# A change to a kernel

A Trainium2 kernel in raw Bass. Each change is traced through the code before it is run; then its result is given, and at the end why.

## The inputs

From the reference program:

~~~python
D_MODEL = 1024
BATCH = 1
SEQ = 2048
DEPTH = 1
CHUNK = 64
HEAD_DIM = 64
SB_WIDTH = D_MODEL // 2
N_SB_HEADS = SB_WIDTH // HEAD_DIM
POOL_WINDOWS = (2, 4, 8, 16)
N_POOL_GROUPS = len(POOL_WINDOWS)
POOL_WIDTH = D_MODEL // 2
POOL_GROUP_DIM = POOL_WIDTH // N_POOL_GROUPS
N_BRANCHES = 2
MIX_PROJ_WIDTH = 3 * SB_WIDTH + POOL_WIDTH + N_BRANCHES * D_MODEL
Q_BLOCK = 128
N_EXPERT_GROUPS = 4
EXPERTS_PER_GROUP = 8
N_EXPERTS = N_EXPERT_GROUPS * EXPERTS_PER_GROUP
TOP_K_INNER = 2
D_EXPERT = D_MODEL // 2
MOE_BLOCK = 256
N_MOD = 6
EPS = 1e-6
kernel_name = 'hybrid_stickbreak_pool_hmoe_block'
_drawn_inputs = setup_inputs
def setup_inputs(seed: int = 0) -> dict:
    key = jax.random.key(seed)
    ks = jax.random.split(key, 20)
    f32 = jnp.float32
    def nrm(k, shape, scale):
        return jax.random.normal(k, shape, f32) * scale
    L = DEPTH
    return {
        'x': nrm(ks[0], (BATCH, SEQ, D_MODEL), 1.0),
        'c': nrm(ks[1], (BATCH, D_MODEL), 1.0),
        'norm1_g': 1.0 + nrm(ks[2], (L, D_MODEL), 0.05),
        'norm2_g': 1.0 + nrm(ks[3], (L, D_MODEL), 0.05),
        'w_ada': nrm(ks[4], (L, D_MODEL, N_MOD * D_MODEL), 0.5 * D_MODEL ** -0.5),
        'b_ada': nrm(ks[5], (L, N_MOD * D_MODEL), 0.01),
        'w_in': nrm(ks[6], (L, D_MODEL, MIX_PROJ_WIDTH), D_MODEL ** -0.5),
        'pool_w': nrm(ks[7], (L, N_POOL_GROUPS, POOL_GROUP_DIM, POOL_GROUP_DIM), POOL_GROUP_DIM ** -0.5),
        'pool_scale': 1.0 + nrm(ks[8], (L, POOL_WIDTH), 0.1),
        'w_branch_sb': nrm(ks[9], (L, SB_WIDTH, D_MODEL), SB_WIDTH ** -0.5),
        'w_branch_pool': nrm(ks[10], (L, POOL_WIDTH, D_MODEL), POOL_WIDTH ** -0.5),
        'w_out': nrm(ks[11], (L, D_MODEL, D_MODEL), D_MODEL ** -0.5),
        'w_route_group': nrm(ks[12], (L, D_MODEL, N_EXPERT_GROUPS), D_MODEL ** -0.5),
        'b_route_group': nrm(ks[13], (L, N_EXPERT_GROUPS), 0.01),
        'w_route_expert': nrm(ks[14], (L, N_EXPERT_GROUPS, D_MODEL, EXPERTS_PER_GROUP), D_MODEL ** -0.5),
        'b_route_expert': nrm(ks[15], (L, N_EXPERT_GROUPS, EXPERTS_PER_GROUP), 0.01),
        'w_exp_gate': nrm(ks[16], (L, N_EXPERTS, D_MODEL, D_EXPERT), D_MODEL ** -0.5),
        'w_exp_up': nrm(ks[17], (L, N_EXPERTS, D_MODEL, D_EXPERT), D_MODEL ** -0.5),
        'w_exp_down': nrm(ks[18], (L, N_EXPERTS, D_EXPERT, D_MODEL), D_EXPERT ** -0.5),
        'norm_f_g': 1.0 + nrm(ks[19], (D_MODEL,), 0.05),
    }
def setup_inputs(seed=0):
    import zlib
    import numpy as np
    out = dict(_drawn_inputs(seed))
    spreads = {}
    factors = {'norm1_g': 4.256,
     'norm2_g': 3.151,
     'b_ada': 4.518,
     'pool_scale': 3.355,
     'b_route_group': 8.0,
     'b_route_expert': 8.0}
    for name, (base, spread) in spreads.items():
        noise = np.random.default_rng([zlib.crc32(name.encode()), seed]).standard_normal(out[name].shape)
        drawn = base * np.exp(spread * noise) if base else spread * noise
        out[name] = __import__('jax').numpy.asarray(drawn.astype(out[name].dtype))
    for name, factor in factors.items():
        out[name] = (out[name] * factor).astype(out[name].dtype)
    return out
~~~

## The kernel

This version passes the check below. Parts that the changes do not touch are left out, as marked.

~~~python
from contextlib import ExitStack
import concourse.bass as bass
from concourse import mybir
ALU = mybir.AluOpType
ACT = mybir.ActivationFunctionType
AX_X = mybir.AxisListType.X
F32 = mybir.dt.float32
I32 = mybir.dt.int32
U32 = mybir.dt.uint32
F32R = mybir.dt.float32r
ds = bass.ds
P = 128
SEQ, D = 2048, 1024
KD = D // P
TILES = SEQ // P
BANK = 512
HD = 64
SBW = D // 2
PAIRS = SBW // P
POOLW = D // 2
GROUPS = 4
WINDOWS = (2, 4, 8, 16)
PAD = 16
EPS = 1e-6
EG, EPG = 4, 8
NE = EG * EPG
F = D // 2
KF = F // P
BLOCKS = 2 * SEQ // P + NE
K_OFF, V_OFF, P_OFF, GS_OFF, GP_OFF = SBW, 2 * SBW, 3 * SBW, 3 * SBW + POOLW, 3 * SBW + POOLW + D
class Scope:
    numbers = []
    def __init__(self, nc, stack, tag):
        self.nc, self.stack, self.tag = nc, stack, tag
    def sb(self, name, shape, dt=F32):
        return self.stack.enter_context(self.nc.sbuf_tensor(f"{self.tag}_{name}", shape, dt))
    def ps(self, name, shape, dt=F32):
        return self.stack.enter_context(self.nc.psum_tensor(f"{self.tag}_{name}", shape, dt))
    def sem(self, name):
        handle = self.stack.enter_context(self.nc.semaphore(f"{self.tag}_{name}"))
        self.numbers.append(handle.num)
        return handle
    def sems(self, name, n):
        return [self.sem(f"{name}{k}") for k in range(n)]
# ... lines 45 to 50 left out
        def _(pool):
            pool.sem_clear(range(first, end))
# ... lines 53 to 55 left out
        filled, cut, ints, floats = s.sem("filled"), s.sem("cut"), s.sem("ints"), s.sem("floats")
        iota_i = s.sb("iota_i", [P, P], I32)
        block = stack.enter_context(nc.Block())
# ... lines 59 to 79 left out
def modulation_phase(nc, ins, mod1, mod2, gate2):
    SLOTS_W, N = 3, 6 * D // BANK
    with ExitStack() as stack:
# ... lines 83 to 89 left out
        w_loaded = s.sems("w_loaded", SLOTS_W)
# ... lines 91 to 94 left out
        block = stack.enter_context(nc.Block())
        @block.sync
        def _(sp):
            sp.dma_start(c_col[:], ins["c"][0].rearrange("(p k) -> p k", k=KD)).then_inc(c_loaded, 16)
            sp.dma_start(mod1[:], ins["b_ada"][0:1, 0:2 * D].partition_broadcast(P)).then_inc(b_loaded, 16)
            sp.dma_start(mod2[:], ins["b_ada"][0:1, 2 * D:5 * D].partition_broadcast(P)).then_inc(b_loaded, 16)
            sp.dma_start(gate2[:], ins["b_ada"][0:1, 5 * D:].partition_broadcast(P)).then_inc(b_loaded, 16)
            with sp.Fori(0, N // SLOTS_W) as i:
                for u in range(SLOTS_W):
                    sp.wait_ge(product_done, i * SLOTS_W + u + 1)
                    sp.dma_start(w[:, u], w_ada[:, :, ds(i * (SLOTS_W * BANK) + u * BANK, BANK)]).then_inc(w_loaded[u], 16)
        @block.scalar
        def _(act):
            act.dma_start(g[:, 0], ins["norm1_g"][0:1].partition_broadcast(P)).then_inc(g_loaded, 16)
            act.dma_start(g[:, 1], ins["norm2_g"][0:1].partition_broadcast(P)).then_inc(g_loaded, 16)
            act.wait_ge(c_loaded, 16)
            act.activation(c_sig[:], c_col[:], ACT.Sigmoid).then_inc(sig_done, 1)
        @block.tensor
        def _(pe):
            pe.sem_inc(product_done, SLOTS_W)
            pe.wait_ge(wide_done, KD)
            with pe.Fori(0, N // SLOTS_W) as i:
                for u in range(SLOTS_W):
                    pe.wait_ge(w_loaded[u], i * 16 + 16)
                    pe.wait_ge(added, i * SLOTS_W + u + 1)
                    for k in range(KD):
                        mm = pe.matmul(out[:, u], c_wide[:, k], w[:, u, k], start=(k == 0), stop=(k == KD - 1))
                    mm.then_inc(product_done, 1)
        @block.vector
        def _(dve):
            dve.sem_inc(added, SLOTS_W)
            dve.memset(ones[:], 1.0).then_inc(ones_set, 1)
            dve.wait_ge(sig_done, 1)
            dve.tensor_tensor(c_act[:], c_col[:], c_sig[:], ALU.mult).then_inc(act_done, 1)
            dve.wait_ge(ones_set, 1)
            dve.wait_ge(act_done, 1)
            for k in range(KD):
                dve.tensor_scalar(c_wide[:, k], ones[:], c_act[:, k:k + 1], None, ALU.mult).then_inc(wide_done, 1)
            dve.wait_ge(b_loaded, 48)
            for n in range(N):
                dve.wait_ge(product_done, SLOTS_W + n + 1)
                out_row, at = (mod1, 0) if n * BANK < 2 * D else (mod2, 2 * D) if n * BANK < 5 * D else (gate2, 5 * D)
                part = out_row[:, n * BANK - at:(n + 1) * BANK - at]
                dve.tensor_tensor(part, part, out[:, n % SLOTS_W], ALU.add).then_inc(added, 1)
            dve.wait_ge(added, SLOTS_W + N)
            dve.wait_ge(g_loaded, 32)
# ... lines 141 to 209 stand in the diff
    RING = 3
    steps = []
    for q in range(TILES):
        for k in range(q, TILES, CHUNK):
            steps.append((q, k, min(CHUNK, TILES - k), k == q, k + CHUNK >= TILES))
    N = len(steps)
    PIECES = CHUNKS * KD
    last_step = {q: n for n, (q, _, _, _, last) in enumerate(steps) if last}
    PIECES_AT = (24, 27, 30)
    with ExitStack() as stack:
        s = Scope(nc, stack, "att")
        PARTS = ("high", "low")
        raw = s.sb("raw", [P, KD, P])
        w = [s.sb(f"w_{part}", [P, 3, KD, P], F32R) for part in PARTS]
        piece = [s.sb(f"piece_{part}", [P, RING, BANK], F32R) for part in PARTS]
        q_sides = [s.sb(f"q_sides{h}", [P, SEQ], F32R) for h in range(2)]
        k_twice = [s.sb(f"k_twice{h}", [P, SEQ], F32R) for h in range(2)]
        k_low = s.sb("k_low", [P, SEQ], F32R)
        vT = s.sb("vT", [P, SEQ + 1])
# ... lines 229 to 234 left out
        z = s.ps("z", [P, 4, BANK])
        turned = s.ps("turned", [P, 2, BANK])
        acc = s.ps("acc", [P, 2, BANK])
        banks = ((z[:, 0], z[:, 1], z[:, 2]), (z[:, 3], turned[:, 0], turned[:, 1]))
        w0_loaded, w_high, w_low, v_pad = s.sem("w0_loaded"), s.sem("w_high"), s.sem("w_low"), s.sem("v_pad")
        piece_high, piece_low, piece_used = s.sem("piece_high"), s.sem("piece_low"), s.sem("piece_used")
# ... lines 241 to 243 left out
        turn_done, prodT_done, pv_done = s.sem("turn_done"), s.sem("prodT_done"), s.sem("pv_done")
        o_done, o_stored = s.sem("o_done"), s.sems("o_stored", 2)
        w_in = ins["w_in"][0].rearrange("(k p) n -> p k n", p=P)
        block = stack.enter_context(nc.Block())
        def at(g, n, h):
            return g * (2 * N) + (2 * n + h + 1)
        def side(h, other=False):
            a = HD * (1 - h if other else h)
            return slice(a, a + HD)
# ... lines 253 to 265 left out
        def _(pe):
            pe.sem_inc(piece_used, RING)
            pe.wait_ge(v_pad, 1)
            with pe.Fori(0, PAIRS) as g:
                pe.wait_ge(w_low, g * 3 + 3)
                def turn_dv(c):
# ... lines 272 to 274 left out
                    for t in range(CHUNK):
                        mm = pe.transpose(acc[:, c % 2, t * P:(t + 1) * P], dvT[:, c % 2, t * P:(t + 1) * P], const["ident"][:])
                    mm.then_inc(dv_turned, 1)
                for c in range(CHUNKS):
# ... lines 279 to 281 left out
                    for k in range(KD):
                        n = c * KD + k
                        pe.wait_ge(piece_low, g * PIECES + (n + 1))
                        for j in range(3):
                            for a, b in ((0, 0), (0, 1), (1, 0)):
                                mm = pe.matmul(banks[c % 2][j], w[a][:, j, k], piece[b][:, n % RING],
# ... lines 288 to 402 left out
        def _(dve):
            def low(out, source, high):
                return dve.tensor_tensor(out, source, high.bitcast(F32), ALU.subtract)
# ... lines 406 to 408 left out
            def take(g, c):
                tokens = slice(c * BANK, (c + 1) * BANK)
# ... lines 411 to 428 left out
            for j in range(3):
                dve.wait_ge(w_high, j + 1)
                low(w[1][:, j], raw[:], w[0][:, j]).then_inc(w_low, 1)
            for n in range(RING):
                split_piece(0, n)
            with dve.Fori(0, PAIRS) as g:
                projections(dve, g, split_piece, take)
                step_v(g, CHUNKS - 1)
                dve.wait_ge(dv_turned, g * CHUNKS + CHUNKS)
# ... lines 438 to 441 left out
                for n, (q, k, m, first, last) in enumerate(steps):
# ... lines 443 to 445 left out
                    for h in range(2):
                        dve.wait_ge(stay_done, at(g, n, h))
                        if n >= 2:
                            dve.wait_ge(turn_done, at(g, n - 2, h))
# ... lines 450 to 455 left out
                        dve.tensor_tensor_scan(prod[:, h, n % 2, 0:m * P], stay[:, h, n % 2, 0:m * P], mask, start,
                                               ALU.mult, ALU.max).then_inc(prod_done, 1)
# ... lines 458 to 463 left out
        @block.sync
        def _(sp):
            sp.sem_inc(o_stored[0], 16)
            sp.sem_inc(o_stored[1], 16)
            with sp.Fori(0, PAIRS) as g:
                for q in range(TILES):
                    sp.wait_ge(o_done, g * TILES + (q + 2))
# ... lines 471 to 585 stand in the diff
    with ExitStack() as stack:
        s = Scope(nc, stack, "mix")
        PARTS = ("high", "low")
        raw_g, raw_b = s.sb("raw_g", [P, 2, KD, P]), s.sb("raw_b", [P, 2, KS, P])
        wg = [[s.sb(f"wg{j}_{part}", [P, KD, P], F32R) for part in PARTS] for j in range(2)]
        wb = [[s.sb(f"wb{j}_{part}", [P, KS, P], F32R) for part in PARTS] for j in range(2)]
        o, op = s.sb("o", [P, 2, SBW]), s.sb("op", [P, 2, BANK])
        hTb = [s.sb(f"hT_{part}", [P, KD, BANK], F32R) for part in PARTS]
        oT = [s.sb(f"oT_{part}", [P, KS, BANK], F32R) for part in PARTS]
        opT = [s.sb(f"opT_{part}", [P, KS, BANK], F32R) for part in PARTS]
        gate, part = s.sb("gate", [P, 2, BANK]), s.sb("part", [P, 2, BANK])
        mT = s.sb("mT", [P, BANK])
        gate_ps, branch_ps, turned = s.ps("gate_ps", [P, 2, BANK]), s.ps("branch_ps", [P, 2, BANK]), s.ps("turned", [P, 2, BANK])
        w_loaded, o_loaded, op_loaded, stored = s.sems("w_loaded", 2), s.sems("o_loaded", 2), s.sems("op_loaded", 2), s.sem("stored")
        w_high, wg_low, w_low = s.sem("w_high"), s.sem("wg_low"), s.sem("w_low")
        hT_high, hT_low, oT_high, oT_low = s.sem("hT_high"), s.sem("hT_low"), s.sem("oT_high"), s.sem("oT_low")
        opT_high, opT_low = s.sem("opT_high"), s.sem("opT_low")
        turn_done, gate_mm, branch_mm = s.sem("turn_done"), s.sem("gate_mm"), s.sem("branch_mm")
        gate_done, part_done, mT_done = s.sem("gate_done"), s.sem("part_done"), s.sem("mT_done")
        w_in = ins["w_in"][0].rearrange("(k p) n -> p k n", p=P)
        w_sb = ins["w_branch_sb"][0].rearrange("(k p) n -> p k n", p=P)
        w_pl = ins["w_branch_pool"][0].rearrange("(k p) n -> p k n", p=P)
        block = stack.enter_context(nc.Block())
        @block.sync
        def _(sp):
            with sp.Fori(0, NB) as b:
                with sp.Fori(0, KD) as d:
                    for j, (off, wbr) in enumerate(((GS_OFF, w_sb), (GP_OFF, w_pl))):
                        sp.wait_ge(w_low, b * UNITS + 2 * d + (j + 1))
                        sp.dma_start(raw_g[:, j], w_in[:, :, ds(d * P + off, P)]).then_inc(w_loaded[j], 16)
                        sp.dma_start(raw_b[:, j], wbr[:, :, ds(d * P, P)]).then_inc(w_loaded[j], 16)
        @block.gpsimd
        def _(pool):
            with pool.Fori(0, NB) as b:
                for t in range(TB):
                    pool.wait_ge(turn_done, b * TB + (t + 1))
                    pool.dma_start(o[:, t % 2], o_dram[ds(b * BANK + t * P, P), :]).then_inc(o_loaded[t % 2], 16)
                for k in range(KS):
                    pool.wait_ge(opT_low, b * KS + (k + 1))
                    pool.dma_start(op[:, k % 2], opT_dram[k * P:(k + 1) * P, ds(b * BANK, BANK)]).then_inc(op_loaded[k % 2], 16)
        @block.tensor
        def _(pe):
            def product(to, w, x, blocks, before=None):
                for k in range(blocks):
# ... lines 630 to 633 left out
                    mm = pe.matmul(to, w[1][:, k], x[0][:, k], start=False, stop=(k == blocks - 1))
# ... lines 635 to 650 left out
            def turn(b):
                for t in range(TB):
                    pe.wait_ge(o_loaded[t % 2], b * (8 * TB) + 16 * (t // 2 + 1))
                    if t >= 2:
                        pe.wait_ge(oT_low, b * TB + (t - 1))
                    for k in range(KS):
                        mm = pe.transpose(turned[:, t % 2, k * P:(k + 1) * P], o[:, t % 2, k * P:(k + 1) * P], const["ident"][:])
                    mm.then_inc(turn_done, 1)
# ... lines 659 to 664 left out
        def all_units(eng, split_hT, start, unit, split, finish, hT_before):
            def tokens(b, more):
# ... lines 667 to 713 left out
            def finish(b, d):
                act.wait_ge(mT_done, b * KD + d + 2)
                act.dma_start(mT_dram[ds(d * P, P) if not isinstance(d, int) else slice(d * P, (d + 1) * P), ds(b * BANK, BANK)],
                              mT[:]).then_inc(stored, 16)
# ... lines 718 to 725 left out
            def low(out, source, high, done):
                dve.tensor_tensor(out, source, high.bitcast(F32), ALU.subtract).then_inc(done, 1)
# ... lines 728 to 765 left out
        PARTS = ("high", "low")
# ... lines 767 to 771 left out
        hT = [s.sb(f"hT{u}", [P, KD, P]) for u in range(2)]
        wr = s.sb("wr", [P, KD, EG + NE])
        bias = s.sb("bias", [P, EG + NE])
        junk = s.sb("junk", [P, D])
        ssq, rms, rstd = s.sb("ssq", [P, 2]), s.sb("rms", [P, 2]), s.sb("rstd", [P, 2])
        proj = s.ps("proj", [P, 2, D])
        turned = s.ps("turned", [P, KD * P])
        routed = s.ps("routed", [P, 2, BANK])
        w_loaded, m_loaded, x_loaded, wr_loaded = s.sems("w_loaded", 2), s.sems("m_loaded", 2), s.sems("x_loaded", 2), s.sem("wr_loaded")
        w_high, w_low, m_high, m_low = s.sem("w_high"), s.sem("w_low"), s.sem("m_high"), s.sem("m_low")
        x2_stored, h_stored = s.sems("x2_stored", 2), s.sems("h_stored", 2)
        proj_done, gate_done, x2_done = s.sem("proj_done"), s.sem("gate_done"), s.sem("x2_done")
        ssq_done, rms_done, rstd_done, h_done = s.sem("ssq_done"), s.sem("rms_done"), s.sem("rstd_done"), s.sem("h_done")
        normed, turn_done, hT_done, route_done, logits_done = (s.sem("normed"), s.sem("turn_done"), s.sem("hT_done"),
                                                               s.sem("route_done"), s.sem("logits_done"))
        gate1, shift, scale = mod2[:, 0:D], mod2[:, D:2 * D], mod2[:, 2 * D:3 * D]
        w_out = ins["w_out"][0].rearrange("(k p) n -> p k n", p=P)
        merged = mT_dram.rearrange("(k p) t -> p k t", p=P)
        block = stack.enter_context(nc.Block())
        @block.gpsimd
        def _(pool):
            def load(i, u):
                pool.wait_ge(m_low, 2 * i + (u + 1))
                pool.dma_start(raw_m[:, u], merged[:, :, ds(i * (2 * P) + u * P, P)]).then_inc(m_loaded[u], 16)
                pool.wait_ge(normed, 2 * i + (u + 1))
                pool.wait_ge(x2_stored[u], i * 16 + 16)
                pool.dma_start(x[:, u], ins["x"][0, ds(i * (2 * P) + u * P, P), :]).then_inc(x_loaded[u], 16)
            with pool.Fori(0, TILES // 2) as i:
                for u in range(2):
                    load(i, u)
# ... lines 802 to 838 left out
            def turn(i, u):
                pe.wait_ge(h_done, 2 * i + (u + 1))
                pe.wait_ge(hT_done, 2 * i + (u + 1))
                for k in range(KD):
                    mm = pe.transpose(turned[:, k * P:(k + 1) * P], h[:, u, k * P:(k + 1) * P], const["ident"][:])
                mm.then_inc(turn_done, 1)
# ... lines 845 to 872 left out
            def square(i, u):
                act.wait_ge(x2_done, 2 * i + (u + 2))
                act.activation(junk[:], x[:, u], ACT.Square, accum_out=ssq[:, u:u + 1]).then_inc(ssq_done, 1)
                act.wait_ge(ssq_done, 2 * i + (u + 1))
                act.activation(rms[:, u:u + 1], ssq[:, u:u + 1], ACT.Sqrt, bias=const["eps"][:],
                               scale=1.0 / D).then_inc(rms_done, 1)
# ... lines 879 to 908 left out
            def low(out, source, high, done):
                dve.tensor_tensor(out, source, high.bitcast(F32), ALU.subtract).then_inc(done, 1)
# ... lines 911 to 929 left out
            def take(i, u):
                dve.wait_ge(route_done, 2 * i + (u + 3))
                dve.tensor_tensor(logits[:, ds(2 * i + u, 1), :].rearrange("p a n -> p (a n)"), routed[:, u, 0:EG + NE],
                                  bias[:], ALU.add).then_inc(logits_done, 1)
# ... lines 934 to 984 left out
        filled, end, base = s.sb("filled", [P, NE]), s.sb("end", [P, NE]), s.sb("base", [P, NE])
# ... lines 986 to 993 left out
        done, exp_done, weight_done, ranked, rows_found = (s.sem("done"), s.sem("exp_done"), s.sem("weight_done"),
                                                           s.sem("ranked"), s.sem("rows_found"))
        at = {}
        count = [0]
        block = stack.enter_context(nc.Block())
# ... lines 999 to 1085 left out
        def _(act):
            act.wait_ge(done, at["group_gap"])
            act.activation(tmp4[:], tmp4[:], ACT.Exp).then_inc(exp_done, 1)
            act.wait_ge(done, at["best_gap"])
            act.activation(gap[:], gap[:], ACT.Sigmoid).then_inc(weight_done, 1)
# ... lines 1091 to 1102 left out
def experts_phase(nc, ins, const, gate2, tables, h2_dram, y_dram):
    ZERO_COLS = 256
    HALF = KD * F // 2
    PIECES = 6
# ... lines 1107 to 1110 left out
        raw = s.sb("raw", [P, PIECES, HALF])
        high, low = s.sb("high", [P, PIECES, HALF], F32R), s.sb("low", [P, PIECES, HALF], F32R)
        row = [s.sb(f"row{u}", [P, 1], U32) for u in range(2)]
        h = [s.sb(f"h{u}", [P, D]) for u in range(2)]
        hT = [[s.sb(f"hT{u}_{part}", [P, KD, P], F32R) for part in ("high", "low")] for u in range(2)]
        sig, gated, act_h = s.sb("sig", [P, F]), s.sb("gated", [P, F]), s.sb("act_h", [P, F])
        act_hT = [s.sb(f"act_hT_{part}", [P, KF, P], F32R) for part in ("high", "low")]
# ... lines 1118 to 1120 left out
        turned = s.ps("turned", [P, KD * P])
# ... lines 1122 to 1124 left out
        h_loaded, stored = s.sems("h_loaded", 2), s.sems("stored", 2)
        raw_loaded, high_done, low_done = s.sems("raw_loaded", PIECES), s.sems("high_done", PIECES), s.sems("low_done", PIECES)
        turn_done, hT_high, hT_low = s.sem("turn_done"), s.sem("hT_high"), s.sem("hT_low")
# ... lines 1128 to 1135 left out
        source = (w_gate, w_gate, w_up, w_up, w_down, w_down)
        block = stack.enter_context(nc.Block())
# ... lines 1138 to 1161 left out
            def work(n, u, i, first, last):
                load(n, DOWN)
                if not last:
                    load(n + 2, GATE + UP)
# ... lines 1166 to 1189 left out
            def work(n, u, i, first, last):
                if not first:
                    split_down(n - 1)
                if not last:
                    gather(n + 2, u, i + 1)
                    with pool.If(is_new(pool, n + 1)):
                        split_low(pool, UP[1], ordinal(pool, n + 1))
# ... lines 1197 to 1222 left out
            def turn(n, u, i):
                pe.wait_ge(h_loaded[u], 16 * i + 16)
                pe.wait_ge(hT_low, n + 1)
                for k in range(KD):
                    mm = pe.transpose(turned[:, k * P:(k + 1) * P], h[u][:].rearrange("p (c k) -> p k c", k=KD)[:, k],
                                      const["ident"][:])
                mm.then_inc(turn_done, 1)
# ... lines 1230 to 1292 left out
            def store(n, u):
                act.wait_ge(y_done, n + 2)
                act.dma_start(y_dram[ds(n * P, P), :], y[:, u]).then_inc(stored[u], 16)
# ... lines 1296 to 1337 left out
            def take(n, u, i):
                dve.wait_ge(down_done, n + 3)
                dve.wait_ge(stored[u], 16 * i + 16)
                dve.tensor_tensor(y[:, u], down[:], gate2[:], ALU.mult).then_inc(y_done, 1)
# ... lines 1342 to 1374 left out
def final_phase(nc, ins, const, weight, slot, x2_dram, y_dram, out):
    with ExitStack() as stack:
        s = Scope(nc, stack, "fin")
        B = 3
# ... lines 1379 to 1381 left out
        g, junk = s.sb("g", [P, D]), s.sb("junk", [P, D])
        ssq, rms, rstd = s.sb("ssq", [P, TILES]), s.sb("rms", [P, TILES]), s.sb("rstd", [P, TILES])
        x_loaded, y_loaded, g_loaded, stored = s.sems("x_loaded", B), s.sems("y_loaded", B), s.sem("g_loaded"), s.sems("stored", B)
        first_done, sum_done, x3_done, ssq_done = s.sem("first_done"), s.sem("sum_done"), s.sem("x3_done"), s.sem("ssq_done")
        rms_done, rstd_done, res_done = s.sem("rms_done"), s.sem("rstd_done"), s.sem("res_done")
        block = stack.enter_context(nc.Block())
        @block.gpsimd
        def _(pool):
            for t in range(TILES):
                if t >= B:
                    pool.wait_ge(x3_done, t - B + 1)
                for j, y in enumerate((ya, yb)):
                    pool.indirect_dma_start(y[t % B][:], None, y_dram,
                                            bass.IndirectOffsetOnAxis(ap=slot[:, j, t:t + 1], axis=0)).then_inc(y_loaded[t % B], 16)
# ... lines 1396 to 1409 left out
        def _(act):
# ... lines 1411 to 1414 left out
            for t in range(TILES):
# ... lines 1416 to 1420 left out
                act.activation(rms[:, t:t + 1], ssq[:, t:t + 1], ACT.Sqrt, bias=const["eps"][:],
                               scale=1.0 / D).then_inc(rms_done, 1)
        @block.vector
        def _(dve):
            def combine(t):
                u = t % B
                dve.wait_ge(first_done, t + 1)
                dve.scalar_tensor_tensor(yb[u][:], yb[u][:], weight[:, 1, t:t + 1], ya[u][:], ALU.mult, ALU.add).then_inc(sum_done, 1)
                dve.wait_ge(sum_done, t + 1)
                dve.wait_ge(x_loaded[u], 16 * (t // B + 1))
                dve.tensor_tensor(x[:, u], x[:, u], yb[u][:], ALU.add).then_inc(x3_done, 1)
            def normalise(t):
                u = t % B
                dve.wait_ge(rms_done, t + 1)
                dve.reciprocal(rstd[:, t:t + 1], rms[:, t:t + 1]).then_inc(rstd_done, 1)
                dve.wait_ge(rstd_done, t + 1)
                if t >= B:
                    dve.wait_ge(stored[u], 16 * (t // B))
                dve.scalar_tensor_tensor(res[:, u], x[:, u], rstd[:, t:t + 1], g[:], ALU.mult, ALU.mult).then_inc(res_done, 1)
# ... lines 1440 to 1445 left out
def hybrid_layer_kernel(nc, ins, out):
    Scope.numbers = []
    o_dram = nc.dram_tensor("o_rows", [SEQ, SBW], F32, kind="Internal").ap()
    opT_dram = nc.dram_tensor("opT_rows", [POOLW, SEQ], F32, kind="Internal").ap()
    mT_dram = nc.dram_tensor("mT_rows", [D, SEQ], F32, kind="Internal").ap()
    x2_dram = nc.dram_tensor("x2_rows", [SEQ, D], F32, kind="Internal").ap()
    h2_dram = nc.dram_tensor("h2_rows", [SEQ, D], F32, kind="Internal").ap()
    y_dram = nc.dram_tensor("y_rows", [(BLOCKS + 1) * P, D], F32, kind="Internal").ap()
    with ExitStack() as stack:
        s = Scope(nc, stack, "all")
        const = {
            "ident": s.sb("ident", [P, P]),
            "before": s.sb("before", [P, P]), "ones": s.sb("ones", [P, P]), "causal": s.sb("causal", [P, BANK]),
            "eps": s.sb("eps", [P, 1]), "iota": s.sb("iota", [P, P]), "rows": s.sb("rows", [P, TILES], U32),
        }
        gate2 = s.sb("gate2", [P, D])
        w_loaded = s.sem("w_loaded")
        Scope.numbers = []
        logits = s.sb("logits", [P, TILES, EG + NE])
        weight, slot = s.sb("weight", [P, 2, TILES]), s.sb("slot", [P, 2, TILES], U32)
        constants_phase(nc, const)
        with nc.sbuf_tensor("mod2", [P, 3 * D], F32) as mod2:
# ... lines 1468 to 1477 stand in the diff
                  for name, n in (("expert", BLOCKS + 1), ("new", BLOCKS + 1), ("ordinal", BLOCKS + 1), ("blocks", 2))}
        tables["rows"] = s.sb("slot_rows", [P, BLOCKS + 1], U32)
        dispatch_phase(nc, const, logits, weight, slot, tables)
        experts_phase(nc, ins, const, gate2, tables, h2_dram, y_dram)
        final_phase(nc, ins, const, weight, slot, x2_dram, y_dram, out)
_INS = ["x", "c", "norm1_g", "norm2_g", "w_ada", "b_ada", "w_in", "pool_w", "pool_scale", "w_branch_sb",
        "w_branch_pool", "w_out", "w_route_group", "b_route_group", "w_route_expert", "b_route_expert",
        "w_exp_gate", "w_exp_up", "w_exp_down", "norm_f_g"]
def kernel(**inputs):
# ... lines 1487 to 1490 left out
    arrays, ins = {}, {}
    for name in _INS:
# ... lines 1493 to 1497 left out
        ins[name] = nc.dram_tensor(f"in_{name}", a.shape, mybir.dt.from_np(a.dtype), kind="ExternalInput").ap()
    out = nc.dram_tensor("out_rows", (1, SEQ, D), F32, kind="ExternalOutput").ap()
# ... lines 1500 to 1502 left out
~~~

## The check

Each version is built for the chip and then run in the instruction-level simulator with its race detector on. The run must end, and the outputs must be finite and agree with the reference within bounds. A version can fail by a data race, a semaphore race, a deadlock, NaN or inf, wrong values, a read of memory that it has not written, or a refusal by the build. The simulator fills memory that was never written with NaN and refuses most reads of bytes that still belong to an earlier tile.

## Change 1, to the kernel above

~~~diff
--- before.py
+++ after.py
@@ -141,69 +141,222 @@
             for j, scale in enumerate((mod1[:, D:2 * D], mod2[:, 2 * D:3 * D])):
                 dve.scalar_tensor_tensor(scale, scale, 1.0, g[:, j], ALU.add, ALU.mult).then_inc(act_done, 1)
             dve.wait_ge(act_done, 3)
-def norm1_phase(nc, ins, const, mod1, hT):
+def front_phase(nc, ins, const, mod1, hT, opT_dram):
+    CHUNKS, TC = SEQ // BANK, BANK // P
+    RING = 3
+    L = BANK + PAD
     with ExitStack() as stack:
-        s = Scope(nc, stack, "n1")
+        s = Scope(nc, stack, "fr")
+        PARTS = ("high", "low")
         x, h = s.sb("x", [P, 2, D]), s.sb("h", [P, 2, D])
         junk = s.sb("junk", [P, D])
         ssq, rms, rstd = s.sb("ssq", [P, 2]), s.sb("rms", [P, 2]), s.sb("rstd", [P, 2])
-        turned = s.ps("turned", [P, 2, KD * P])
-        x_loaded = s.sems("x_loaded", 2)
-        ssq_done, rms_done, rstd_done = s.sem("ssq_done"), s.sem("rms_done"), s.sem("rstd_done")
-        scaled, turn_done, hT_done = s.sem("scaled"), s.sem("turn_done"), s.sem("hT_done")
-        h_done = s.sem("h_done")
+        raw = s.sb("raw", [P, 2, KD, P])
+        w = [s.sb(f"w_{part}", [P, GROUPS, KD, P], F32R) for part in PARTS]
+        w2, p_scale = s.sb("w2", [P, GROUPS, P]), s.sb("p_scale", [P, GROUPS])
+        piece = [s.sb(f"piece_{part}", [P, RING, BANK], F32R) for part in PARTS]
+        pT = s.sb("pT", [P, 2, GROUPS, L])
+        sums, mean, inv = s.sb("sums", [P, 2, L]), s.sb("mean", [P, 2, BANK]), s.sb("inv", [P, PAD])
+        opT = s.sb("opT", [P, 2, BANK])
+        turned = s.ps("turned", [P, KD * P])
+        proj, mapped = s.ps("proj", [P, GROUPS, BANK]), s.ps("mapped", [P, 2, BANK])
+        x_loaded, raw_loaded, small_loaded, stored = s.sems("x_loaded", 2), s.sems("raw_loaded", 2), s.sem("small_loaded"), s.sems("stored", 2)
+        ssq_done, rms_done, rstd_done, scaled, h_done = (s.sem("ssq_done"), s.sem("rms_done"), s.sem("rstd_done"),
+                                                         s.sem("scaled"), s.sem("h_done"))
+        turn_done, hT_done, w_high, w_low = s.sem("turn_done"), s.sem("hT_done"), s.sem("w_high"), s.sem("w_low")
+        piece_high, piece_low, piece_used = s.sem("piece_high"), s.sem("piece_low"), s.sem("piece_used")
+        pT_done, filled, sums_done, mean_done = s.sem("pT_done"), s.sem("filled"), s.sem("sums_done"), s.sem("mean_done")
+        map_done, opT_done = s.sem("map_done"), s.sem("opT_done")
         shift, scale = mod1[:, 0:D], mod1[:, D:2 * D]
+        w_in = ins["w_in"][0].rearrange("(k p) n -> p k n", p=P)
         block = stack.enter_context(nc.Block())
+        def schedule(norm=None, project=None, pool=None, project_end=None, pool_end=None):
+            for i in range(CHUNKS + 2):
+                for q in range(TC):
+                    if i < CHUNKS and norm:
+                        norm(i * TC + q)
+                    if 0 <= i - 1 < CHUNKS and project:
+                        project(i - 1, q)
+                    if 0 <= i - 2 < CHUNKS and pool:
+                        pool(i - 2, q)
+                if 0 <= i - 1 < CHUNKS and project_end:
+                    project_end(i - 1)
+                if 0 <= i - 2 < CHUNKS and pool_end:
+                    pool_end(i - 2)
+        def tokens(i):
+            c = CHUNKS - 1 - i
+            return slice(c * BANK, (c + 1) * BANK)
         @block.sync
         def _(sp):
-            with sp.Fori(0, TILES // 2) as i:
-                for u in range(2):
-                    sp.wait_ge(scaled, 2 * i + u + 1)
-                    sp.dma_start(x[:, u], ins["x"][0, ds(i * (2 * P) + u * P, P), :]).then_inc(x_loaded[u], 16)
+            def load_x(n):
+                if n >= 2:
+                    sp.wait_ge(scaled, n - 1)
+                t = TILES - 1 - n
+                sp.dma_start(x[:, n % 2], ins["x"][0, t * P:(t + 1) * P, :]).then_inc(x_loaded[n % 2], 16)
+                if n < GROUPS:
+                    if n >= 2:
+                        sp.wait_ge(w_low, n - 1)
+                    sp.dma_start(raw[:, n % 2], w_in[:, :, P_OFF + n * P:P_OFF + (n + 1) * P]).then_inc(raw_loaded[n % 2], 16)
+                if n == GROUPS:
+                    sp.dma_start(w2[:], ins["pool_w"][0].rearrange("g c n -> c g n")).then_inc(small_loaded, 16)
+                    sp.dma_start(p_scale[:], ins["pool_scale"][0].rearrange("(g p) -> p g", p=P),
+                                 allow_slow_non_contiguous=True).then_inc(small_loaded, 16)
+            def store(i):
+                for g in range(GROUPS):
+                    n = i * GROUPS + g
+                    sp.wait_ge(opT_done, n + 1)
+                    sp.dma_start(opT_dram[g * P:(g + 1) * P, tokens(i)], opT[:, n % 2]).then_inc(stored[n % 2], 16)
+            schedule(norm=load_x, pool_end=store)
+            for u in range(2):
+                sp.wait_ge(stored[u], 8 * CHUNKS * GROUPS)
+        @block.tensor
+        def _(pe):
+            def turn(n):
+                pe.wait_ge(h_done, n + 1)
+                if n:
+                    pe.wait_ge(hT_done, n)
+                for k in range(KD):
+                    mm = pe.transpose(turned[:, k * P:(k + 1) * P], h[:, n % 2, k * P:(k + 1) * P], const["ident"][:])
+                mm.then_inc(turn_done, 1)
+            def project(i, q):
+                if i == 0 and q == 0:
+                    pe.wait_ge(w_low, GROUPS)
+                if i and q == 0:
+                    pe.wait_ge(pT_done, i * (GROUPS + 1) - 1)
+                for k in (2 * q, 2 * q + 1):
+                    n = i * KD + k
+                    pe.wait_ge(piece_low, n + 1)
+                    for g in range(GROUPS):
+                        for a, b in ((0, 0), (0, 1), (1, 0)):
+                            mm = pe.matmul(proj[:, g], w[a][:, g, k], piece[b][:, n % RING],
+                                           start=(k == 0 and a + b == 0), stop=(k == KD - 1 and a == 1))
+                    mm.then_inc(piece_used, 1)
+            def pool(i, q):
+                if q:
+                    map_group(i, q - 1)
+            def map_group(i, g):
+                n = i * GROUPS + g
+                if n == 0:
+                    pe.wait_ge(small_loaded, 32)
+                pe.wait_ge(mean_done, n + 1)
+                if n >= 2:
+                    pe.wait_ge(opT_done, n - 1)
+                pe.matmul(mapped[:, n % 2], w2[:, g], mean[:, n % 2], start=True, stop=True).then_inc(map_done, 1)
+            schedule(norm=turn, project=project, pool=pool, pool_end=lambda i: map_group(i, GROUPS - 1))
         @block.scalar
         def _(act):
-            def square(i, u):
-                act.wait_ge(x_loaded[u], i * 16 + 16)
-                act.activation(junk[:], x[:, u], ACT.Square, accum_out=ssq[:, u:u + 1]).then_inc(ssq_done, 1)
-                act.wait_ge(ssq_done, 2 * i + u + 1)
-                act.activation(rms[:, u:u + 1], ssq[:, u:u + 1], ACT.Sqrt, bias=const["eps"][:],
+            def square(n):
+                act.wait_ge(x_loaded[n % 2], 16 * (n // 2 + 1))
+                if n >= 2:
+                    act.wait_ge(rstd_done, n - 1)
+                act.activation(junk[:], x[:, n % 2], ACT.Square, accum_out=ssq[:, n % 2:n % 2 + 1]).then_inc(ssq_done, 1)
+                act.wait_ge(ssq_done, n + 1)
+                act.activation(rms[:, n % 2:n % 2 + 1], ssq[:, n % 2:n % 2 + 1], ACT.Sqrt, bias=const["eps"][:],
                                scale=1.0 / D).then_inc(rms_done, 1)
-            def evacuate(i, u):
-                act.wait_ge(turn_done, 2 * i + (u + 3))
-                act.copy(hT[:, :, ds(i * (2 * P) + u * P, P)], turned[:, u].rearrange("p (k t) -> p k t", k=KD)).then_inc(hT_done, 1)
-            act.sem_inc(hT_done, 2)
-            square(0, 0)
-            with act.Fori(0, TILES // 2 - 1) as i:
-                square(i, 1)
-                evacuate(i, 0)
-                square(i + 1, 0)
-                evacuate(i, 1)
-            square(TILES // 2 - 1, 1)
-            evacuate(TILES // 2 - 1, 0)
-            evacuate(TILES // 2 - 1, 1)
-            act.wait_ge(hT_done, 2 + TILES)
+            def norm(n):
+                if n + 1 < TILES:
+                    square(n + 1)
+                if n < GROUPS:
+                    act.wait_ge(raw_loaded[n % 2], 16 * (n // 2 + 1))
+                    act.copy(w[0][:, n], raw[:, n % 2]).then_inc(w_high, 1)
+                t = TILES - 1 - n
+                act.wait_ge(turn_done, n + 1)
+                act.copy(hT[:, :, t * P:(t + 1) * P], turned[:].rearrange("p (k t) -> p k t", k=KD)).then_inc(hT_done, 1)
+            def project(i, q):
+                act.wait_ge(hT_done, (i + 1) * TC)
+                for k in (2 * q, 2 * q + 1):
+                    n = i * KD + k
+                    if n >= RING:
+                        act.wait_ge(piece_used, n - RING + 1)
+                    act.copy(piece[0][:, n % RING], hT[:, k, tokens(i)]).then_inc(piece_high, 1)
+            def take(i):
+                act.wait_ge(piece_used, (i + 1) * KD)
+                if i >= 2:
+                    act.wait_ge(mean_done, (i - 1) * GROUPS)
+                for g in range(GROUPS):
+                    act.copy(pT[:, i % 2, g, 0:BANK], proj[:, g]).then_inc(pT_done, 1)
+                if i:
+                    act.wait_ge(pT_done, i * (GROUPS + 1) - 1)
+                    act.copy(pT[:, i % 2, :, BANK:L], pT[:, 1 - i % 2, :, 0:PAD]).then_inc(pT_done, 1)
+            def finish(i, g):
+                n = i * GROUPS + g
+                if n == 0:
+                    act.wait_ge(small_loaded, 32)
+                if n >= 2:
+                    act.wait_ge(stored[n % 2], 16 * (n // 2))
+                act.wait_ge(map_done, n + 1)
+                act.mul(opT[:, n % 2], mapped[:, n % 2], p_scale[:, g:g + 1]).then_inc(opT_done, 1)
+            def pool(i, q):
+                if q >= 2:
+                    finish(i, q - 2)
+            def pool_end(i):
+                finish(i, GROUPS - 2)
+                finish(i, GROUPS - 1)
+            square(0)
+            schedule(norm=norm, project=project, pool=pool, project_end=take, pool_end=pool_end)
+            act.wait_ge(hT_done, TILES)
+        @block.gpsimd
+        def _(pool):
+            pool.memset(pT[:, 0, :, BANK:L], 0.0).then_inc(filled, 1)
+            for j in range(PAD):
+                pool.memset(inv[:, j:j + 1], 1.0 / (PAD - j)).then_inc(filled, 1)
         @block.vector
         def _(dve):
-            dve.sem_inc(scaled, 2)
-            with dve.Fori(0, TILES // 2) as i:
-                for u in range(2):
-                    dve.wait_ge(rms_done, 2 * i + u + 1)
-                    dve.reciprocal(rstd[:, u:u + 1], rms[:, u:u + 1]).then_inc(rstd_done, 1)
-                    dve.wait_ge(rstd_done, 2 * i + u + 1)
-                    dve.wait_ge(turn_done, 2 * i + u + 1)
-                    dve.scalar_tensor_tensor(h[:, u], x[:, u], rstd[:, u:u + 1], scale, ALU.mult, ALU.mult).then_inc(scaled, 1)
-                    dve.wait_ge(scaled, 2 * i + (u + 3))
-                    dve.tensor_tensor(h[:, u], h[:, u], shift, ALU.add).then_inc(h_done, 1)
-        @block.tensor
-        def _(pe):
-            pe.sem_inc(turn_done, 2)
-            with pe.Fori(0, TILES // 2) as i:
-                for u in range(2):
-                    pe.wait_ge(h_done, 2 * i + u + 1)
-                    pe.wait_ge(hT_done, 2 * i + u + 1)
-                    for k in range(KD):
-                        mm = pe.transpose(turned[:, u, k * P:(k + 1) * P], h[:, u, k * P:(k + 1) * P], const["ident"][:])
-                    mm.then_inc(turn_done, 1)
+            done = 0
+            def chained(ins_):
+                nonlocal done
+                done += 1
+                ins_.then_inc(sums_done, 1)
+                dve.wait_ge(sums_done, done)
+            def low(out, source, high, sem):
+                dve.tensor_tensor(out, source, high.bitcast(F32), ALU.subtract).then_inc(sem, 1)
+            def norm(n):
+                u = n % 2
+                dve.wait_ge(rms_done, n + 1)
+                dve.reciprocal(rstd[:, u:u + 1], rms[:, u:u + 1]).then_inc(rstd_done, 1)
+                dve.wait_ge(rstd_done, n + 1)
+                if n >= 2:
+                    dve.wait_ge(turn_done, n - 1)
+                dve.scalar_tensor_tensor(h[:, u], x[:, u], rstd[:, u:u + 1], scale, ALU.mult, ALU.mult).then_inc(scaled, 1)
+                dve.wait_ge(scaled, n + 1)
+                dve.tensor_tensor(h[:, u], h[:, u], shift, ALU.add).then_inc(h_done, 1)
+            def norm_ahead(n):
+                if n + 1 < TILES:
+                    norm(n + 1)
+                if n < GROUPS:
+                    dve.wait_ge(w_high, n + 1)
+                    low(w[1][:, n], raw[:, n % 2], w[0][:, n], w_low)
+            def project(i, q):
+                for k in (2 * q, 2 * q + 1):
+                    n = i * KD + k
+                    dve.wait_ge(piece_high, n + 1)
+                    low(piece[1][:, n % RING], hT[:, k, tokens(i)], piece[0][:, n % RING], piece_low)
+            def means(i, g):
+                n = i * GROUPS + g
+                width = WINDOWS[g]
+                if n == 0:
+                    dve.wait_ge(filled, 1 + PAD)
+                if g == 0:
+                    dve.wait_ge(pT_done, (i + 1) * (GROUPS + 1) - 1)
+                p = pT[:, i % 2, g]
+                src, length = p, L
+                for level in range(g + 1):
+                    out = sums[:, level % 2]
+                    length -= 1 << level
+                    chained(dve.tensor_tensor(out[:, 0:length], src[:, 0:length], src[:, 1 << level:length + (1 << level)], ALU.add))
+                    src = out
+                if n >= 2:
+                    dve.wait_ge(map_done, n - 1)
+                m = mean[:, n % 2]
+                whole = BANK - (width - 1 if i == 0 else 0)
+                op = dve.scalar_tensor_tensor(m[:, 0:whole], src[:, 0:whole], 1.0 / width, p[:, 0:whole], ALU.mult, ALU.subtract)
+                if i == 0:
+                    chained(op)
+                    chained(dve.tensor_tensor(m[:, whole:BANK], src[:, whole:BANK], inv[:, PAD - (width - 1):PAD], ALU.mult))
+                    op = dve.tensor_tensor(m[:, whole:BANK], m[:, whole:BANK], p[:, whole:BANK], ALU.subtract)
+                op.then_inc(mean_done, 1)
+            norm(0)
+            schedule(norm=norm_ahead, project=project, pool=means)
 def attention_phase(nc, ins, const, hT, o_dram, w_loaded):
     CHUNK = BANK // P
     CHUNKS = SEQ // BANK
@@ -471,115 +624,6 @@
                     sp.dma_start(o_dram[q * P:(q + 1) * P, ds(g * P, P)], o[:, q % 2]).then_inc(o_stored[q % 2], 16)
             for u in range(2):
                 sp.wait_ge(o_stored[u], 16 + 8 * TILES * PAIRS)
-def pool_phase(nc, ins, const, hT, opT_dram):
-    L = SEQ + PAD
-    CH = SEQ // BANK
-    with ExitStack() as stack:
-        s = Scope(nc, stack, "pool")
-        w = s.sb("w", [P, 2, KD, P])
-        w2 = s.sb("w2", [P, GROUPS, P])
-        p_scale = s.sb("p_scale", [P, GROUPS])
-        pT = s.sb("pT", [P, 2, L])
-        sums = s.sb("sums", [P, 2, L])
-        mean = s.sb("mean", [P, 2, SEQ])
-        inv = s.sb("inv", [P, PAD])
-        opT = s.sb("opT", [P, SEQ])
-        proj, mapped = s.ps("proj", [P, 4, BANK]), s.ps("mapped", [P, 4, BANK])
-        w_loaded, small_loaded, filled = s.sems("w_loaded", 2), s.sem("small_loaded"), s.sem("filled")
-        proj_done, pT_done, dve_done = s.sem("proj_done"), s.sem("pT_done"), s.sem("dve_done")
-        mean_done, map_done, opT_done, stored = s.sem("mean_done"), s.sem("map_done"), s.sem("opT_done"), s.sem("stored")
-        w_in = ins["w_in"][0].rearrange("(k p) n -> p k n", p=P)
-        block = stack.enter_context(nc.Block())
-        @block.sync
-        def _(sp):
-            sp.dma_start(w2[:], ins["pool_w"][0].rearrange("g c n -> c g n")).then_inc(small_loaded, 16)
-            sp.dma_start(p_scale[:], ins["pool_scale"][0].rearrange("(g p) -> p g", p=P), allow_slow_non_contiguous=True).then_inc(small_loaded, 16)
-            for g in range(GROUPS):
-                if g >= 2:
-                    sp.wait_ge(proj_done, CH * (g - 1))
-                sp.dma_start(w[:, g % 2], w_in[:, :, P_OFF + g * P:P_OFF + (g + 1) * P]).then_inc(w_loaded[g % 2], 16)
-            for g in range(GROUPS):
-                sp.wait_ge(opT_done, CH * (g + 1))
-                sp.dma_start(opT_dram[g * P:(g + 1) * P, :], opT[:]).then_inc(stored, 16)
-            sp.wait_ge(stored, 16 * GROUPS)
-        @block.tensor
-        def _(pe):
-            def project(g):
-                pe.wait_ge(w_loaded[g % 2], 16 * (g // 2 + 1))
-                for c in range(CH):
-                    if g:
-                        pe.wait_ge(pT_done, CH * (g - 1) + c + 1)
-                    for k in range(KD):
-                        mm = pe.matmul(proj[:, c], w[:, g % 2, k], hT[:, k, c * BANK:(c + 1) * BANK],
-                                       start=(k == 0), stop=(k == KD - 1))
-                    mm.then_inc(proj_done, 1)
-            def map_group(g):
-                if g == 0:
-                    pe.wait_ge(small_loaded, 32)
-                pe.wait_ge(mean_done, g + 1)
-                for c in range(CH):
-                    if g:
-                        pe.wait_ge(opT_done, CH * (g - 1) + c + 1)
-                    pe.matmul(mapped[:, c], w2[:, g], mean[:, g % 2, c * BANK:(c + 1) * BANK],
-                              start=True, stop=True).then_inc(map_done, 1)
-            for g in range(GROUPS):
-                project(g)
-                if g:
-                    map_group(g - 1)
-            map_group(GROUPS - 1)
-        @block.scalar
-        def _(act):
-            def take(g):
-                for c in range(CH):
-                    act.wait_ge(proj_done, CH * g + c + 1)
-                    if g >= 2:
-                        act.wait_ge(mean_done, g - 1)
-                    act.copy(pT[:, g % 2, c * BANK:(c + 1) * BANK], proj[:, c]).then_inc(pT_done, 1)
-            def finish(g):
-                if g == 0:
-                    act.wait_ge(small_loaded, 32)
-                else:
-                    act.wait_ge(stored, 16 * g)
-                for c in range(CH):
-                    act.wait_ge(map_done, CH * g + c + 1)
-                    act.mul(opT[:, c * BANK:(c + 1) * BANK], mapped[:, c], p_scale[:, g:g + 1]).then_inc(opT_done, 1)
-            for g in range(GROUPS):
-                take(g)
-                if g:
-                    finish(g - 1)
-            finish(GROUPS - 1)
-        @block.gpsimd
-        def _(pool):
-            for b in (pT, sums):
-                for u in range(2):
-                    pool.memset(b[:, u, SEQ:L], 0.0).then_inc(filled, 1)
-            for j in range(PAD):
-                pool.memset(inv[:, j:j + 1], 1.0 / (PAD - j)).then_inc(filled, 1)
-        @block.vector
-        def _(dve):
-            done = 0
-            def chained(ins_):
-                nonlocal done
-                done += 1
-                ins_.then_inc(dve_done, 1)
-                dve.wait_ge(dve_done, done)
-            dve.wait_ge(filled, 4 + PAD)
-            for g, width in enumerate(WINDOWS):
-                dve.wait_ge(pT_done, CH * (g + 1))
-                p = pT[:, g % 2]
-                src = p
-                for level in range(g + 1):
-                    out = sums[:, level % 2]
-                    chained(dve.tensor_tensor(out[:, 0:SEQ], src[:, 0:SEQ], src[:, 1 << level:SEQ + (1 << level)], ALU.add))
-                    src = out
-                if g >= 2:
-                    dve.wait_ge(map_done, CH * (g - 1))
-                m, tail = mean[:, g % 2], width - 1
-                chained(dve.scalar_tensor_tensor(m[:, 0:SEQ - tail], src[:, 0:SEQ - tail], 1.0 / width,
-                                                 p[:, 0:SEQ - tail], ALU.mult, ALU.subtract))
-                chained(dve.tensor_tensor(m[:, SEQ - tail:SEQ], src[:, SEQ - tail:SEQ], inv[:, PAD - tail:PAD], ALU.mult))
-                dve.tensor_tensor(m[:, SEQ - tail:SEQ], m[:, SEQ - tail:SEQ], p[:, SEQ - tail:SEQ],
-                                  ALU.subtract).then_inc(mean_done, 1)
 def branches_phase(nc, ins, const, hT, o_dram, opT_dram, mT_dram):
     NB, TB, KS = SEQ // BANK, BANK // P, SBW // P
     UNITS = 2 * KD
@@ -1468,10 +1512,9 @@
             with nc.sbuf_tensor("hT", [P, KD, SEQ], F32) as hT:
                 with nc.sbuf_tensor("mod1", [P, 2 * D], F32) as mod1:
                     modulation_phase(nc, ins, mod1, mod2, gate2)
-                    norm1_phase(nc, ins, const, mod1, hT)
+                    front_phase(nc, ins, const, mod1, hT, opT_dram)
                 attention_phase(nc, ins, const, hT, o_dram, w_loaded)
                 clear_phase(nc)
-                pool_phase(nc, ins, const, hT, opT_dram)
                 branches_phase(nc, ins, const, hT, o_dram, opT_dram, mT_dram)
             output_phase(nc, ins, const, mod2, logits, mT_dram, x2_dram, h2_dram)
         tables = {name: s.sb(f"block_{name}", [P, n], I32)
~~~

### Trace

**Step 1. The diff in order.**
- Hunk 1 replaces `norm1_phase` with `front_phase`. It adds SBUF `raw`, `w`, `w2`, `p_scale`, `piece`, `pT`, `sums`, `mean`, `inv` and `opT`. PSUM holds `turned`, `proj` and `mapped`. New semaphores run from `raw_loaded` to `opT_done`. A shared `schedule` orders SP, PE, ACT and DVE. Tiles run backwards, `t = TILES - 1 - n`.
- Hunk 2 removes `pool_phase` and all its waits and buffers.
- Hunk 3 calls `front_phase(..., opT_dram)` inside the `mod1` scope and drops the later pool call.

**Step 2. Space and banks.** `turned` is 1024 fp32, 2 banks. `proj` is 4 and `mapped` is 2, so 8 banks exactly. In SBUF per partition, x 8, h 8, junk 4, raw 8, w 32, w2 2, piece 12, pT 16.5, sums 4.1, mean 4 and opT 4 make about 103 KiB. hT 64, mod2 12, mod1 8, gate2 4 and the constants and logits of about 7 bring it to roughly 198 KiB. The Trainium skill's SBUF page gives about 208 usable, so there is room by this count.

**Step 3. Legality.** GpSimd only runs memsets into SBUF (`pT`, `inv`). ACT reads PSUM, and ACT and DVE write only SBUF. Each matmul has 512 columns in one bank. `start=(k == 0 and a + b == 0)` fires once per bank per chunk, and each g has its own bank, so no open group loses its bits. All are legal.

**Step 4. Arithmetic of the pooled part.** L = 528. For g = 3 the length goes 527, 525, 521, 513, and the slice end `length + (1 << level)` equals the previous length, so no unwritten byte is read. Chunk i = 0 covers tokens 1536 to 2047, and its pad is zeroed by GpSimd. DVE waits `filled >= 17`, matching 1 + 16 increments. For i = 1 the pad comes from `pT[:, 0, :, 0:PAD]`, the start of the chunk to the right. The tail uses `inv[:, PAD - (width - 1):PAD]`, starting at 1/(width-1), as the removed phase did. Values look right.

**Step 5. `pT_done`.** `take(0)` gives 4, `take(1)` 9, `take(2)` 14, `take(3)` 19. PE at project(i, 0) waits 4, 9, 14 for i = 1, 2, 3. DVE waits 4, 9, 14, 19. Can `take(2)` overwrite `pT[:, 0, :, 0:PAD]` while the carry copy of `take(1)` reads it? PE passes 9, which includes the carry, before project(2, 0). `take(2)` then waits `piece_used` 24, so that read is done.

**Step 6. Normalisation handshakes.** x slot n % 2 is reloaded after `scaled >= n - 1`, which is the read of tile n-2. That read follows `rms_done`, so ACT's own read is covered too. h waits `turn_done` n-1, `turned` waits `hT_done` n, and rms waits `rstd_done` n-1. The raw slot waits `w_low` n-1, which lies behind `w_high`. The counts match the slots.

**Step 7. Piece ring.** ACT at piece n waits `piece_used >= n - 2`. For n = 9 (i = 1, q = 0) that is 7, all of which PE finishes in the previous chunk. DVE's write to `piece[1]` follows `piece_high` and so inherits the wait. `proj` is read after 8, 16, 24 and 32 uses. This closes.

**Step 8. Can the four in-order streams all progress through the schedule?** The suspicious pair is SP, which mixes loads and stores, and ACT, which looks one tile ahead. Call the schedule index s.
SP: `schedule(norm=load_x, pool_end=store)`. For s = 0 and 1 it issues loads 0 to 7. At s = 2 it issues loads 8, 9, 10 and 11, then `store(0)`, since 0 <= s - 2. Load 12 comes only at s = 3, q = 0, after `store(0)`.
`store(0)` contains `sp.wait_ge(opT_done, n + 1)` for n = 0, 1, 2, 3, so SP must see `opT_done` reach 4 before load 12 is issued.

**Step 9. ACT at s = 2.** Within each q the order is norm, project, pool.
- q = 0: norm(8), with square(9); project(1, 0); pool does nothing.
- q = 1: norm(9), with square(10); project(1, 1).
- q = 2: norm(10), with square(11); project(1, 2); `finish(0, 0)`, so `opT_done` becomes 1.
- q = 3: norm(11). It begins with `if n + 1 < TILES: square(n + 1)`, that is square(12), whose first line is `act.wait_ge(x_loaded[n % 2], 16 * (n // 2 + 1))`: `x_loaded[0] >= 112`.

Loads 0, 2, 4, 6, 8 and 10 bring `x_loaded[0]` to 96. The seventh increment needs load 12.

**Step 10. Does anything break the loop?** `opT_done` is incremented only by ACT in `finish`. `finish(0, 1)` sits in pool(0, 3), after norm(11) in ACT's stream; `finish(0, 2)` and `finish(0, 3)` sit in `pool_end(0)`, later still. SP stores n = 0 once `opT_done` is 1, then waits for 2. ACT waits for x tile 12. SP is the only engine that issues the x loads, and neither stream can skip its wait. There is no initial `sem_inc` on `x_loaded` or `opT_done` in the new phase. The cycle holds on every schedule: SP waits for `opT_done >= 2`, ACT waits for `x_loaded[0] >= 112`.

**Step 11. Is the point reached?** At s = 0 and s = 1 SP has no store, so loads 0 to 7 flow. square(8), at norm(7) of s = 1, needs load 8, and SP issues it straight after load 7 since `pool_end` is inactive at s = 1. `take(0)` waits `piece_used` 8, which PE delivers in s = 1. means(0, 0) needs `pT_done` 4, and PE's map of group 0 needs `mean_done` 1 and `small_loaded` 32, issued at load 4. So `finish(0, 0)` completes and the streams arrive at step 10's state.

**Step 12. Remaining place.** For i > 0 the last operation of `means` reads `sums` and is not chained before the next group writes `sums[:, 0]`. This is a write after read on one in-order DVE queue. The VectorE page's warning concerns read after write and does not settle the detector's view. It first arises at s = 3, beyond the stall.

**Step 13. Weighing.** Space, operands, values and slot counts show no fault in the printed lines. The `sums` reuse is only possible and lies later. The SP/ACT cycle at s = 2, q = 3 is certain and met first. The forecast is a deadlock in `front_phase`, with DVE and PE then starving behind ACT.

Verdict before the run: it deadlocks (chance of passing: 3 in 100).

### Result

The version deadlocked.

~~~text
DeadlockException: Deadlock detected!
simulate(): machine quiescent with 41 timeline(s) still parked — deadlock:
  core 0 I-1077: parked on SemWait { wait: SyncWait { sync_type: semaphore, id: 117, ant_name: Some("fr_x_loaded0"), wait_mode: sem_ge_imm, wait_value: Some(112), wait_reg: None }, receive_overhead_ns: 4 }
  core 0 I-1389: parked on SemWait { wait: SyncWait { sync_type: semaphore, id: 125, ant_name: Some("fr_rms_done"), wait_mode: sem_ge_imm, wait_value: Some(13), wait_reg: None }, receive_overhead_ns: 7 }
  core 0 I-1567: parked on SemWait { wait: SyncWait { sync_type: semaphore, id: 96, ant_name: Some("barrier_Pool_Activation_PE_DVE_SP_gather"), wait_mode: sem_ge_imm, wait_value: Some(4), wait_reg: None }, receive_overhead_ns: 8 }
  core 0 I-279: parked on SemWait { wait: SyncWait { sync_type: semaphore, id: 141, ant_name: Some("fr_opT_done"), wait_mode: sem_ge_imm, wait_value: Some(2), wait_reg: None }, receive_overhead_ns: 0 }
  core 0 I-629: parked on SemWait { wait: SyncWait { sync_type: semaphore, id: 134, ant_name: Some("fr_piece_low"), wait_mode: sem_ge_imm, wait_value: Some(15), wait_reg: None }, receive_overhead_ns: 29 }
[cut]
~~~

## Trying a fix

Steps 8 to 10 found this cycle. I-279 is SP's store wait, fr_opT_done for 2; I-1077 is ACT's square(12), fr_x_loaded0 for 112. DVE's fr_rms_done 13 and PE's fr_piece_low 15 starve behind ACT. The stores need a queue that issues no x load.

~~~diff
--- before.py
+++ after.py
@@ -202,10 +202,5 @@
                     sp.dma_start(p_scale[:], ins["pool_scale"][0].rearrange("(g p) -> p g", p=P),
                                  allow_slow_non_contiguous=True).then_inc(small_loaded, 16)
-            def store(i):
-                for g in range(GROUPS):
-                    n = i * GROUPS + g
-                    sp.wait_ge(opT_done, n + 1)
-                    sp.dma_start(opT_dram[g * P:(g + 1) * P, tokens(i)], opT[:, n % 2]).then_inc(stored[n % 2], 16)
-            schedule(norm=load_x, pool_end=store)
+            schedule(norm=load_x)
             for u in range(2):
                 sp.wait_ge(stored[u], 8 * CHUNKS * GROUPS)
@@ -301,4 +296,9 @@
             for j in range(PAD):
                 pool.memset(inv[:, j:j + 1], 1.0 / (PAD - j)).then_inc(filled, 1)
+            for i in range(CHUNKS):
+                for g in range(GROUPS):
+                    n = i * GROUPS + g
+                    pool.wait_ge(opT_done, n + 1)
+                    pool.dma_start(opT_dram[g * P:(g + 1) * P, tokens(i)], opT[:, n % 2]).then_inc(stored[n % 2], 16)
         @block.vector
         def _(dve):
~~~

GpSimd now waits only for opT_done, so SP reaches load 12 and ACT reaches finish(0, 1). Each stored semaphore still gets 8 stores, 128 in all, and SP still waits for them at the end. No buffer or semaphore is added. The remaining risk is code that the stall hid: the unchained last read of sums for i > 0, and the values of the pooled part. In-order DVE execution makes the first unlikely to fail. Chance of passing: 85 in 100.

The patched version failed with a data race.

~~~text
RaceCondition: Single-core race (core 0)
WRITE(fr_sums) without proper synchronization with prior op READ(fr_sums) which is DVE instruction #129, but this WRITE is only synchronized with DVE instructions through #128.
Prior Instruction I-1464 : DVE TensorScalarPtr wait:S[fr_map_done]>=5 out=[dt.float32@fr_mean_set:[[1024, 128], [1, 512]]] in=[dt.float32@fr_sums_set:[[1056, 128], [1, 512]], 0.125, dt.float32@fr_pT_set+3168:[[4224, 128], [1, 512]]] op0=AluOpType.mult reverse0=False op1=AluOpType.subtract reverse1=False apply_transpose=False is_tensor_scalar_addr=False is_scalar_tensor_tensor=True is_tensor_tensor_scan=False negate_second_output=False  update:S[fr_mean_done]++1
[cut]
~~~

### A second try, on top of the first

The cycle is gone: the first cause held, and a race that it hid now shows. I-1464, the READ side, has scale 0.125, so width 8 and g = 2. Its map_done wait of 5 gives n = 6, hence i = 1. It reads sums[:, 0] and increments mean_done outside chained. The WRITE is level 0 of group 3. Between them lie norm_ahead(15), which calls no norm, and project(2, 3), whose piece_high waits do not cover this read. For n = 4 the wait in norm(14) on scaled covered the same reuse. Change 1's conditional chaining set this off; step 12 had left it open. The next group has to wait for mean_done >= n before it writes sums. One wait at the head of means covers every group, in place of relying on norms that end at tile 15.

~~~diff
--- before.py
+++ after.py
@@ -335,4 +335,6 @@
                 n = i * GROUPS + g
                 width = WINDOWS[g]
+                if n:
+                    dve.wait_ge(mean_done, n)
                 if n == 0:
                     dve.wait_ge(filled, 1 + PAD)
~~~

Every group ends with one increment of mean_done, so n counts exactly the earlier groups, the last reads of sums included. All those increments stand earlier in DVE's own stream, so no cycle can form. The counts on h, rstd, piece, pT, mean and opT show no second reuse without a wait. What remains is the numerical comparison and the phases after this one, which the earlier stops never reached. Chance of passing: 88 in 100.

The patched version passed the check.

The run confirms that the cycle and the `sums` race are both gone and that later phases pass; the patched version was not run on a chip. The patch cures both faults and keeps the change, giving up DVE's freedom to start a group before the last one completes. "The stores need a queue that issues no x load" is too strong: stores placed behind load 12 on SP would break the cycle too. The first try called the unchained last read of `sums` "unlikely to fail"; that proved false.

## Why change 1 failed

The deciding rule for the first fault comes from the code: each engine's stream runs in order, and no other increment of `opT_done` or `x_loaded[0]` exists. Before the change, `norm1_phase` had only x loads on SP, and `pool_phase` issued all its weight loads before its first store.

The hang page lists unsatisfiable semaphore waits as a hang cause, so a chip would hang too (not run).

The second fault has its own rule, shown by the race report: the check wants a DVE write that reuses a buffer to be ordered by a wait or an explicit drain after the earlier read, even when both are DVE instructions in one queue. In `pool_phase` both operations that read `sums` for the mean, the `scalar_tensor_tensor` and the `tensor_tensor` on the tail after it, were inside `chained(...)`, so DVE waited for them before the next group. Change 1 kept that wait only for `i == 0`. What a chip does with this write after read was not run.

The trace in hindsight. The forecast was right. Steps 8 to 10 decided it, and those steps hold. Step 13's "DVE and PE then starving behind ACT" is confirmed by the waits printed for those two engines.

Step 12's doubt, the unchained last read of `sums`, was a real fault for the check. The first run stopped at index 2, before that reuse starts at index 3. The run of the first try reached it and reported a data race. The patched version closes it with `if n: dve.wait_ge(mean_done, n)`. Step 12 was right to leave the point open, and one queue's order was not enough for the detector. Step 2's estimate of about 198 KiB agrees with a build that reached simulation.

To carry over. When one in-order queue carries both prefetch loads and result stores, and another engine works one tile ahead, list both streams in issue order at the first index where all stages overlap. Check that no store's wait stands before a load which that store's producer needs first. When a chained wait is made conditional, check that the next reuse of the buffer still has a wait behind the last read.
